# A change to a kernel

A Trainium2 kernel in raw Bass. Each change is traced through the code before it is run; then its result is given, and at the end why.

## The inputs

From the reference program:

~~~python
D_MODEL = 1024
BATCH = 1
SEQ = 256
DEPTH = 1
PLE_DIM = 256
EPS = 1e-6
GLA_HEADS = 4
GLA_DK = 128
GLA_DV = 256
GLA_QK_W = GLA_HEADS * GLA_DK
GLA_V_W = GLA_HEADS * GLA_DV
GLA_RANK = 16
GLA_TAU = 16.0
GLA_CHUNK = 64
ATT_GROUPS = ((128, 1), (512, 4), (2048, 16))
ATT_HEADS_PER_GROUP = 4
ATT_HEAD_DIM = 64
ATT_HEADS = ATT_HEADS_PER_GROUP * len(ATT_GROUPS)
ATT_W = ATT_HEADS * ATT_HEAD_DIM
ATT_OUT_W = ATT_HEADS_PER_GROUP * ATT_HEAD_DIM
ROT_DIM = ATT_HEAD_DIM // 4
ROPE_THETA = 500000.0
N_EXPERTS = 32
TOP_K = 4
D_EXPERT = D_MODEL
SWIGLU_ALPHA = 1.702
SWIGLU_LIMIT = 7.0
IN_SPLITS = (GLA_QK_W, GLA_QK_W, GLA_V_W, GLA_V_W, 2 * GLA_RANK, ATT_W, ATT_W, ATT_W, D_MODEL, D_MODEL)
IN_COLS = sum(IN_SPLITS)
kernel_name = 'hybrid_gla_dilated_moe_encoder'
_drawn_inputs = setup_inputs
def setup_inputs(seed: int = 0) -> dict:
    key = jax.random.key(seed)
    ks = jax.random.split(key, 24)
    f32 = jnp.float32
    nrm = lambda kk, shape, scale: jax.random.normal(kk, shape, f32) * scale
    gain = lambda kk, shape: 1.0 + 0.02 * jax.random.normal(kk, shape, f32)
    return {
        'x': nrm(ks[0], (BATCH, SEQ, D_MODEL), 1.0),
        'p': nrm(ks[1], (DEPTH, BATCH, SEQ, PLE_DIM), 1.0),
        'positions': jnp.tile(jnp.arange(SEQ, dtype=jnp.int32)[None, :], (BATCH, 1)),
        'norm_mix': gain(ks[2], (DEPTH, D_MODEL)),
        'w_in': nrm(ks[3], (DEPTH, D_MODEL, IN_COLS), D_MODEL ** -0.5),
        'gla_fgate_up': nrm(ks[4], (DEPTH, 2, GLA_RANK, GLA_QK_W), GLA_RANK ** -0.5),
        'gla_fgate_bias': nrm(ks[5], (DEPTH, 2, GLA_QK_W), 0.1),
        'gla_out_norm': gain(ks[6], (DEPTH, GLA_HEADS, GLA_DV)),
        'w_branch_gla': nrm(ks[7], (DEPTH, GLA_V_W, D_MODEL), GLA_V_W ** -0.5),
        'w_branch_attn': nrm(ks[8], (DEPTH, ATT_OUT_W, D_MODEL), ATT_OUT_W ** -0.5),
        'w_out': nrm(ks[9], (DEPTH, D_MODEL, D_MODEL), D_MODEL ** -0.5),
        'norm_ffn': gain(ks[10], (DEPTH, D_MODEL)),
        'router_w': nrm(ks[11], (DEPTH, D_MODEL, N_EXPERTS), D_MODEL ** -0.5),
        'router_b': nrm(ks[12], (DEPTH, N_EXPERTS), 0.01),
        'expert_w1': nrm(ks[13], (DEPTH, N_EXPERTS, D_MODEL, 2 * D_EXPERT), D_MODEL ** -0.5),
        'expert_b1': nrm(ks[14], (DEPTH, N_EXPERTS, 2 * D_EXPERT), 0.01),
        'expert_w2': nrm(ks[15], (DEPTH, N_EXPERTS, D_EXPERT, D_MODEL), D_EXPERT ** -0.5),
        'expert_b2': nrm(ks[16], (DEPTH, N_EXPERTS, D_MODEL), 0.01),
        'norm_ple': gain(ks[17], (DEPTH, D_MODEL)),
        'ple_gate_w': nrm(ks[18], (DEPTH, D_MODEL, D_MODEL), D_MODEL ** -0.5),
        'ple_proj': nrm(ks[19], (DEPTH, PLE_DIM, D_MODEL), PLE_DIM ** -0.5),
        'norm_final': gain(ks[20], (D_MODEL,)),
    }
def setup_inputs(seed=0):
    import zlib
    import numpy as np
    out = dict(_drawn_inputs(seed))
    spreads = {}
    factors = {'gla_out_norm': 3.437,
     'expert_b1': 8.0,
     'expert_b2': 8.0,
     'norm_ple': 152.118,
     'norm_final': 25.695}
    for name, (base, spread) in spreads.items():
        noise = np.random.default_rng([zlib.crc32(name.encode()), seed]).standard_normal(out[name].shape)
        drawn = base * np.exp(spread * noise) if base else spread * noise
        out[name] = jnp.asarray(drawn.astype(out[name].dtype))
    for name, factor in factors.items():
        out[name] = (out[name] * factor).astype(out[name].dtype)
    return out
~~~

## The kernel

This version passes the check below. Parts that the changes do not touch are left out, as marked.

~~~python
from contextlib import ExitStack
import math
import numpy as np
import concourse.bass as bass
from concourse import mybir
F32 = mybir.dt.float32
BF16 = mybir.dt.bfloat16
I32 = mybir.dt.int32
U32 = mybir.dt.uint32
ALU = mybir.AluOpType
ACT = mybir.ActivationFunctionType
AX = mybir.AxisListType.X
P = 128
D = 1024
SEQ = 256
NT = SEQ // P
KC = D // P
EPS = 1e-6
BANK = 512
GH, DK, DV = 4, 128, 256
RANK = 16
TAU = 16.0
CH = 64
NCH = SEQ // CH
AH, HD, GROUPS = 4, 64, 3
# ... lines 26 to 32 left out
NE, TOPK = 32, 4
# ... lines 34 to 38 left out
C_Q, C_K = 0, GH * DK
C_V = C_K + GH * DK
C_R = C_V + GH * DV
C_LOW = C_R + GH * DV
# ... lines 43 to 46 left out
SLABS = [(C_LOW, 2 * RANK, True), (C_Q, 512, True), (C_K, 512, True), (C_V, 512, False), (C_V + 512, 512, False),
# ... lines 48 to 54 left out
def build(nc, x, p, positions, norm_mix, w_in, fgate_up, fgate_bias, out_norm, w_gla, w_att, w_out, norm_ffn,
          router_w, router_b, w1, b1, w2, b2, norm_ple, ple_gate_w, ple_proj, norm_final, out):
    with ExitStack() as ctx:
        def sb(name, shape, dt=F32):
            return ctx.enter_context(nc.sbuf_tensor(name, shape, dt))
        def sem(name):
            return ctx.enter_context(nc.semaphore(name))
# ... lines 62 to 64 left out
        def at(kib, n):
            return AREA[:, kib * 256:kib * 256 + n]
# ... lines 67 to 70 left out
        W_A = slot(0, KC * D).rearrange("p (k n) -> p k n", k=KC)
# ... lines 72 to 92 left out
        X = at(0, 2048).rearrange("p (t d) -> p t d", t=NT)
        H = at(8, 2048).rearrange("p (t d) -> p t d", t=NT)
        HT = at(16, 2048).rearrange("p (k s) -> p k s", k=KC)
        QK_T = at(24, 2048)
        YT = at(24, 2048).rearrange("p (k s) -> p k s", k=KC)
        V = at(32, 2048).rearrange("p (t d) -> p t d", t=NT)
        R = at(40, 2048).rearrange("p (t d) -> p t d", t=NT)
        GA = at(48, 2048).rearrange("p (k s) -> p k s", k=KC)
        GB = at(56, 2048).rearrange("p (k s) -> p k s", k=KC)
        QKA = at(64, 3072).rearrange("p (t f) -> p t f", t=NT)
        VA = at(76, 1536).rearrange("p (t f) -> p t f", t=NT)
        AM = at(82, 1536).bitcast(I32).rearrange("p (t j) -> p t j", t=NT)
        W_B = at(88, 2048).rearrange("p (k n) -> p k n", k=2)
# ... lines 106 to 124 stand in the diff
        TRI = sb("TRI", [P, P])
        MF = sb("MF", [P, CH])
        MB = sb("MB", [P, CH])
        IOS = sb("IOS", [P, CAP])
        IO32 = sb("IO32", [P, NE])
        UB = sb("UB", [NE, D])
        VEC = slot(6, P)[0:40, :]
        COL = sb("COL", [P, 40])
        RW = sb("RW", [P, KC, NE])
        RB = sb("RB", [1, NE])
# ... lines 135 to 137 left out
        SS = sb("SS", [P, 16])
        POSI = sb("POSI", [P, NT], I32)
# ... lines 140 to 145 left out
        MX = sb("MX", [P, 4 * 8])
        LOG = sb("LOG", [P, NT, NE])
        TOP = sb("TOP", [P, NT, 8])
        TOPI = sb("TOPI", [P, NT, 8], U32)
        TOPF = sb("TOPF", [P, NT, 8])
        TW = sb("TW", [P, NT, 8])
        GATES = sb("GATES", [P, NT, NE])
        SEL = sb("SEL", [P, NT, NE])
        RANKS = sb("RANKS", [P, NT, NE])
        GATT = sb("GATT", [NE, SEQ])
        CNT = sb("CNT", [P, 1])
        CNTI = sb("CNTI", [P, 1], I32)
        SELT = sb("SELT", [P, NE], BF16)
        SELE = sb("SELE", [P, 2, CAP], BF16)
        SELI = sb("SELI", [P, 2, NE], I32)
        PS = ctx.enter_context(nc.psum_tensor("PS", [P, 8, BANK], F32))
        def bank(i, n=BANK, base=0):
            return PS[:, i, base:base + n]
# ... lines 164 to 173 stand in the diff
        vec_turned, cols_ready = sem("vec_turned"), sem("cols_ready")
        slab_done, slab_act, slab_dve, sil = sem("slab_done"), sem("slab_emptied_act"), sem("slab_emptied_dve"), sem("r_sigmoid")
        z_done, z_read, z_abs, lse_part, g_cum = sem("z_done"), sem("z_read"), sem("z_abs"), sem("z_log"), sem("g_cum")
        diff, expd, expd_used = sem("gla_diff"), sem("gla_exp"), sem("gla_exp_used")
        qt_ready, kst_ready, scores_done, st_ready = sem("qt_ready"), sem("kst_ready"), sem("gla_scores"), sem("st_ready")
        kst_turned, kstok_ready, kv_done, state_ready = sem("kst_turned"), sem("kstok_ready"), sem("kv_done"), sem("state_ready")
        o_done, o_sq, y_ready = sem("o_done"), sem("o_squares"), sem("y_ready")
        ang_ready, trig, rotated = sem("ang_ready"), sem("trig_ready"), sem("rotated")
        qka_turned, qkat_ready = sem("qka_turned"), sem("qkat_ready")
        att_s, att_masked, att_max, att_exp, att_prob = (sem(n) for n in ("att_scores", "att_masked", "att_max", "att_exp", "att_prob"))
        att_t, pt_ready, att_o, yat_ready = sem("att_turned"), sem("pt_ready"), sem("att_out"), sem("yat_ready")
        a_done, a_used, b_done, m_ready = sem("branch_a_done"), sem("branch_a_used"), sem("branch_b_done"), sem("merged")
        mix_done, x_mixed = sem("mix_done"), sem("x_mixed")
        p_turned, ptt_ready, pp_done, pp_ready = sem("p_turned"), sem("ptt_ready"), sem("pp_done"), sem("pp_ready")
        log_done, log_read, logits_max, top_exp = sem("log_done"), sem("log_read"), sem("top_ready"), sem("top_exp")
        sel_ready, rank_done, gatt_done, gatt_ready, b2_done = (sem(n) for n in ("sel_ready", "rank_done", "gatt_done", "gatt_ready", "b2_done"))
        flag_ready, b1p_ready, b2_added = sem("flag_ready"), sem("b1p_ready"), sem("b2_added")
        land = [sem(f"w_land{s}") for s in range(WSLOTS)]
        w_used = sem("w_used")
        onehot, gd_ready, tg_done, gt_ready = sem("onehot_ready"), sem("gd_ready"), sem("gd_turned"), sem("gt_ready")
        ga_done, ht_ready, hid_done, gate_in = sem("gathered"), sem("hte_ready"), sem("hid_done"), sem("gate_ready")
# ... lines 195 to 201 stand in the diff
                count[s.name] = count.get(s.name, 0) + 1
                ins.then_inc(s, 1)
                eng.wait_ge(s, count[s.name])
            return step
        def past(eng, s, n):
            if not isinstance(n, int) or n > 0:
                eng.wait_ge(s, n)
        def runtime_pass(eng, body):
            body(0)
            eng.wait_ge(flag_ready, 1)
            most = eng.value_load(CNTI[0:1, 0:1], min_val=0, max_val=SEQ)
            with eng.If(most > CAP):
                with eng.Fori(1, PASSES) as q:
                    body(q)
            eng.nop()
# ... lines 217 to 257 stand in the diff
                        eng.dma_start(RING[:, s, :], w1[0, e, s * P:(s + 1) * P, :]).then_inc(land[s], 16)
                    else:
                        eng.dma_start(RING[:, s, :].rearrange("p (a n) -> p a n", a=2),
                                      w2[0, e, (s - 8) * 2 * P:(s - 7) * 2 * P, :].rearrange("(a p) n -> p a n", p=P)
                                      ).then_inc(land[s], 16)
# ... lines 263 to 269 stand in the diff
                with eng.Fori(first, NE) as e:
                    for s in range(WSLOTS):
                        n = q * NE + e
# ... lines 273 to 275 left out
                            eng.wait_ge(oe_done, n)
                        else:
# ... lines 278 to 288 stand in the diff
            step(eng.memset(UB[:, :], 0.0), u_zero)
            step(eng.memset(IDENT[:, :], 0.0))
# ... lines 291 to 294 left out
            step(eng.affine_select(out=IDENT[:, :], in_=IDENT[:, :], compare_op=ALU.not_equal, fill=1.0, base=0,
# ... lines 296 to 298 left out
            for h in range(2):
                rows = slice(CH * h, CH * h + CH)
                step(eng.affine_select(out=MF[rows, :], in_=MF[rows, :], compare_op=ALU.is_ge, fill=0.0, base=0,
                                       pattern=[[1, CH]], channel_multiplier=-1))
                step(eng.affine_select(out=MB[rows, :], in_=MB[rows, :], compare_op=ALU.is_gt, fill=0.0, base=0,
                                       pattern=[[-1, CH]], channel_multiplier=1))
            step(eng.iota(IOS[:, :], pattern=[[1, CAP]], base=0, channel_multiplier=0, allow_small_or_imprecise_dtypes=True))
# ... lines 306 to 322 stand in the diff
                eng.wait_ge(slab_done, i + 1)
                return 2 * (i % 2)
            b = slab_banks(1)
            step(act(QK_T[:, 0:1024], pair(b), ACT.Copy, scale=float(DK) ** -0.5), slab_act)
            b = slab_banks(2)
            step(act(QK_T[:, 1024:2048], pair(b), ACT.Copy), slab_act)
            eng.wait_ge(z_done, 1)
            for c in range(8):
                ins = act(G_B0[:, c * SEQ:(c + 1) * SEQ], bank(4 + c // 2, SEQ, c % 2 * SEQ), ACT.Identity,
                          bias=COL[:, 32 + c:33 + c])
# ... lines 333 to 364 left out
            for t in range(NT):
                for h in range(GH):
                    step(act(YJUNK[:, 0:DV], PS[:, 4 + 2 * t + h // 2, h % 2 * DV:h % 2 * DV + DV], ACT.Square,
                             accum_out=SS[:, 4 + GH * t + h:5 + GH * t + h]), o_sq)
            eng.wait_ge(inv_ready, 2)
# ... lines 370 to 372 left out
            for n in range(6):
                eng.wait_ge(qka_turned, n + 1)
                step(act(QKAT[:, 2 * n:2 * n + 2, :].rearrange("p c s -> p (c s)"), bank(4 + n % 4), ACT.Copy), qkat_ready)
            def gates_a(i):
                b = slab_banks(i)
                dst = (GA, GA, GB, GB)[i - 12][:, 4 * (i % 2):4 * (i % 2) + 4, :]
                step(act(dst.rearrange("p k s -> p (k s)"), pair(b), ACT.Sigmoid), slab_act)
            def soft(h):
                for t in range(NT):
# ... lines 382 to 385 left out
                    step(act(PROB[t], SCO[t], ACT.Exp, scale=HD ** -0.5, bias=MX[:, 8 + u:9 + u],
                             accum_out=MX[:, 16 + u:17 + u]), att_exp)
# ... lines 388 to 402 left out
            pt_copy(2)
            soft(3)
# ... lines 405 to 420 stand in the diff
                act(SIG, GATE, ACT.Sigmoid, scale=ALPHA).then_inc(sig_ready, 1)
            def a_copy(n):
                eng.wait_ge(at_done, n)
                past(eng, oe_done, n - 1)
                act(AT, bank(5), ACT.Copy).then_inc(at_ready, 1)
            def out_copy(n):
                eng.wait_ge(oe_done, n)
                past(eng, sc_done, 2 * n - 2)
                act(OUTE, bank(4), ACT.Copy).then_inc(oe_ready, 1)
            def moe(q):
                def one(i):
# ... lines 432 to 435 left out
                    act(GT.rearrange("p e t s -> p (e t s)"), bank(4), ACT.Copy).then_inc(gt_ready, 1)
# ... lines 437 to 442 left out
                with eng.Fori(1, PAIRS) as i:
                    one(i)
# ... lines 445 to 456 stand in the diff
            tt, ts, stt = eng.tensor_tensor, eng.tensor_scalar, eng.scalar_tensor_tensor
            def invert(s, n):
                step(ts(s, s, 1.0 / n, EPS, ALU.mult, ALU.add))
                step(eng.reciprocal(s, s), inv_ready)
                inverted[0] += 1
                eng.wait_ge(rms_ready, inverted[0])
            inverted = [0]
            def normed(col):
                invert(SS[:, col:col + NT], D)
                for t in range(NT):
                    step(ts(H[:, t, :], X[:, t, :], SS[:, col + t:col + t + 1], None, ALU.mult), h_ready)
            def turn_copy(use, dst, col):
                for j in range(4):
                    eng.wait_ge(turned, 4 * use + j + 1)
                    step(tt(dst[:, 2 * j:2 * j + 2, :], bank(4 + j).rearrange("p (c s) -> p c s", c=2),
                            COL[:, col + 2 * j:col + 2 * j + 2].unsqueeze(2).broadcast_to([P, 2, SEQ]), ALU.mult), turn_read)
# ... lines 473 to 479 stand in the diff
            step(eng.tensor_copy(COL[:, :], bank(7, 40)), cols_ready)
            turn_copy(0, HT, 0)
            eng.wait_ge(slab_done, 1)
            step(eng.tensor_copy(LOWT[:, :], PS[0:2 * RANK, 0, 0:SEQ]), slab_dve)
            eng.wait_ge(pos_in, 16)
            step(eng.tensor_copy(POSF[:, :], POSI[:, :]))
            for v in range(2):
                step(tt(ANG[:, v, :].rearrange("p (t j) -> p t j", j=HALF), POSF[:, :].unsqueeze(2).broadcast_to([P, NT, HALF]),
# ... lines 488 to 510 left out
            for r in range(3):
                step(ts(SELT[32 * r:32 * r + 32, :], SELI[32 * r:32 * r + 32, 1, :], 0.0, None, ALU.is_equal))
# ... lines 513 to 515 left out
            step(stt(out=G_B0, in0=G_B0, scalar=0.0, in1=G_B1, op0=ALU.min, op1=ALU.subtract))
            half = GH * SEQ
# ... lines 518 to 523 stand in the diff
            two = lambda v: v.rearrange("p (d f) -> p d f", d=2)
            def difference(refs, sign):
                for d in range(2):
                    b = chunks(G_B1, d)
                    ref = b[:, :, refs[d]:refs[d] + 1].broadcast_to([P, GH * NCH, CH])
                    x0, x1 = (b, ref) if sign > 0 else (ref, b)
# ... lines 530 to 553 stand in the diff
            for t in range(NT):
                t1, t2 = heads[:, t, :, 0:HALF], heads[:, t, :, HALF:ROT]
                cos, sin = (CS[:, v, t * HALF:(t + 1) * HALF].unsqueeze(1).broadcast_to([P, 2 * AHEADS, HALF]) for v in range(2))
                rb = [b[:, t] for b in ROTB]
                step(tt(rb[0], t1, cos, ALU.mult))
                step(tt(rb[1], t2, sin, ALU.mult))
                step(tt(rb[2], t2, cos, ALU.mult))
# ... lines 561 to 590 left out
            eng.wait_ge(o_sq, 2 * GH)
# ... lines 592 to 616 left out
            def ya_copy(h):
                eng.wait_ge(att_o, h + 1)
                rows = slice(HD * (h % 2), HD * (h % 2) + HD)
                step(eng.tensor_copy(YAT[rows, h // 2, :], PS[rows, 6, 0:SEQ]), yat_ready)
            def branch_a(j):
                eng.wait_ge(a_done, j + 1)
# ... lines 623 to 632 left out
            for j in range(4):
                eng.wait_ge(b_done, j + 1)
                ga, gb = (g[:, 2 * j:2 * j + 2, :].rearrange("p c s -> p (c s)") for g in (GA, GB))
                step(tt(gb, gb, bank(j), ALU.mult))
                step(tt(ga, ga, gb, ALU.add), m_ready)
            for n in range(4):
                t, c = n // 2, n % 2
                eng.wait_ge(mix_done, n + 1)
# ... lines 641 to 669 stand in the diff
            step(tt(rk, rk, SEL[:, :, :].rearrange("p t e -> p (t e)"), ALU.mult))
# ... lines 671 to 678 stand in the diff
            def step1(ins):
                ins.then_inc(onehot, 1)
            def weigh(j, n):
                eng.wait_ge(onehot, n)
                for e in range(2):
                    ins = tt(GD[:, e, :, :].rearrange("p t (u s) -> p t u s", u=2),
                             ONEHOT[:, :, e, :].unsqueeze(2).broadcast_to([P, NT, 2, CAP]),
                             GATES[:, :, bass.ds(2 * j + e, 1)].unsqueeze(3).broadcast_to([P, NT, 2, CAP]), ALU.mult)
                ins.then_inc(gd_ready, 1)
            def gathered(j, n):
                eng.wait_ge(ga_done, n)
                eng.tensor_copy(SELE[:, :, :], SELT[:, bass.ds(2 * j, 2)].unsqueeze(2).broadcast_to([P, 2, CAP])
                                ).then_inc(sele_ready, 1)
                tt(HTE, pair(2).rearrange("p (k s) -> p k s", k=KC),
                   COL[:, 8:16].unsqueeze(2).broadcast_to([P, KC, 2 * CAP]), ALU.mult).then_inc(ht_ready, 1)
            def swiglu(n):
# ... lines 695 to 697 left out
                ts(UP, hid[:, :, 1], LIMIT, -LIMIT, ALU.min, ALU.max).then_inc(hid_read, 1)
                eng.wait_ge(hid_read, n)
                stt(out=UP, in0=UP, scalar=1.0, in1=GATE, op0=ALU.add, op1=ALU.mult).then_inc(glu_part, 1)
# ... lines 701 to 703 left out
                tt(A, UP, SIG, ALU.mult).then_inc(a_ready, 1)
            def add_x(n, t):
                eng.wait_ge(sc_done, 2 * n - 1 + t)
                tt(X[:, t, :], X[:, t, :], pair(6), ALU.add).then_inc(x_added, 1)
            def moe(q):
                first = q * PAIRS
                if not isinstance(q, int):
                    ts(IOS[:, :], IOS[:, :], float(CAP), None, ALU.add).then_inc(ios_moved, 1)
                    eng.wait_ge(ios_moved, q)
                    eng.wait_ge(tg_done, first)
                    eng.wait_ge(gd_ready, first)
# ... lines 715 to 720 stand in the diff
                        eng.wait_ge(ga_done, m + 1)
# ... lines 722 to 734 left out
                one(0, False)
# ... lines 736 to 772 stand in the diff
            eng.wait_ge(iotas, 1)
            eng.wait_ge(vec_in, 80)
            eng.transpose(bank(7, 40), VEC[:, :], IDENT[0:40, 0:40]).then_inc(vec_turned, 1)
# ... lines 776 to 785 left out
            def slab(i):
                c0, w, by_feature = SLABS[i]
                eng.wait_ge(slab_in[i % 2], 16 * (i // 2 + 1))
                if i >= 2:
                    mine, n = emptied(i - 2)
                    eng.wait_ge(slab_dve if mine else slab_act, n)
                wv = SLAB[i % 2]
                if by_feature:
                    for c in range(-(-w // P)):
                        m = min(P, w - c * P)
                        for k in range(KC):
                            ins = mm(PS[0:m, 2 * (i % 2) + c // 2, c % 2 * SEQ:c % 2 * SEQ + SEQ], wv[:, k, c * P:c * P + m],
                                     HT[:, k, :], start=k == 0, stop=k == KC - 1)
                else:
                    for t in range(NT):
                        for k in range(KC):
                            ins = mm(bank(2 * (i % 2) + t, w), HT[:, k, t * P:(t + 1) * P], wv[:, k, 0:w],
                                     start=k == 0, stop=k == KC - 1)
                ins.then_inc(slab_done, 1)
# ... lines 805 to 807 left out
            eng.wait_ge(u_in, 32)
            eng.wait_ge(slab_dve, 1)
            for c in range(8):
                ins = mm(bank(4 + c // 2, SEQ, c % 2 * SEQ), UB[:, c * P:(c + 1) * P], LOWT[:, :], start=True, stop=True)
            ins.then_inc(z_done, 1)
# ... lines 813 to 816 left out
            for d in range(2):
                for h in range(GH):
                    for c in range(NCH):
                        f = (d * GH + h) * SEQ + c * CH
                        rows = slice(c % 2 * CH, c % 2 * CH + CH)
# ... lines 822 to 834 left out
            eng.wait_ge(slab_dve, 3)
            eng.wait_ge(st_ready, 2)
            eng.wait_ge(kstok_ready, 4)
            for s in range(NCH - 1):
                for dh in range(DH):
                    d, h = dh // GH, dh % GH
                    c = s if d == 0 else NCH - 1 - s
                    rows = slice(c % 2 * CH, c % 2 * CH + CH)
# ... lines 843 to 850 left out
            for c in range(NCH):
                t, rows = c // 2, slice(c % 2 * CH, c % 2 * CH + CH)
                for h in range(GH):
                    o = PS[rows, 4 + 2 * t + h // 2, h % 2 * DV:h % 2 * DV + DV]
                    parts = [(ST[rows, h * P + t * CH:h * P + t * CH + CH], V[rows, t, h * DV:(h + 1) * DV])]
                    if c > 0:
                        parts.append((QIN[:, h * SEQ + c * CH:h * SEQ + c * CH + CH], STATE[8 * (c - 1) + h]))
                    if c < NCH - 1:
                        f = (GH + h) * SEQ + c * CH
                        parts.append((QIN[:, f:f + CH], STATE[8 * (NCH - 2 - c) + GH + h]))
                    for n, (l, r) in enumerate(parts):
# ... lines 862 to 870 stand in the diff
                if n >= 4:
                    eng.wait_ge(qkat_ready, n - 3)
                for c in range(2):
                    for t in range(NT):
                        f = (2 * n + c) * P
                        ins = eng.transpose(bank(4 + n % 4, P, c * SEQ + t * P), QKA[:, t, f:f + P], IDENT[:, :])
                ins.then_inc(qka_turned, 1)
            def scores(h):
                rows = slice(HD * (h % 2), HD * (h % 2) + HD)
# ... lines 880 to 897 left out
            def head_out(h):
                eng.wait_ge(pt_ready, NT * h + NT)
                if h == 0:
                    eng.wait_ge(slab_dve, 5)
                rows = slice(HD * (h % 2), HD * (h % 2) + HD)
# ... lines 903 to 911 left out
            def branch_a(j):
                if j % 2 == 0:
                    eng.wait_ge(slab_act, emptied(14 + j // 2)[1])
                if j == 0:
                    eng.wait_ge(wa_in, 16)
# ... lines 917 to 941 left out
            eng.wait_ge(m_ready, 4)
            eng.wait_ge(wout_in, 16)
            for n in range(4):
                t, c = n // 2, n % 2
# ... lines 946 to 966 stand in the diff
                for k in range(KC):
# ... lines 968 to 974 stand in the diff
                if t:
                    mm(o, ONES[:, :], SEL[:, 0, :], start=False, stop=True)
# ... lines 977 to 992 stand in the diff
                for k in range(KC):
                    for t in range(NT):
                        ins = mm(PS[:, 2 + k // 4, k % 4 * P:k % 4 * P + P], H[:, t, k * P:(k + 1) * P],
# ... lines 996 to 1028 left out
            def scatter(n, e, t):
                eng.wait_ge(oe_ready, n)
                past(eng, x_added, 2 * n - 2 + t)
                for h in range(2):
                    ins = mm(bank(6 + h), GT[CAP * h:CAP * h + CAP, e, t, :], OUTE[CAP * h:CAP * h + CAP, :], start=True, stop=True)
                ins.then_inc(sc_done, 1)
# ... lines 1035 to 1040 stand in the diff
                    eng.wait_ge(ht_ready, m + 1)
# ... lines 1042 to 1047 stand in the diff
                    ins.then_inc(tg_done, 1)
                    if not last:
# ... lines 1050 to 1061 left out
                one(0, False)
                with eng.Fori(1, PAIRS - 1) as i:
# ... lines 1064 to 1069 stand in the diff
            eng.wait_ge(wg_in, 16)
# ... lines 1071 to 1077 stand in the diff
        "norm_ple", "ple_gate_w", "ple_proj", "norm_final"]
def kernel(**inputs):
# ... lines 1080 to 1093 left out
~~~

## The check

Each version is built for the chip and then run in the instruction-level simulator with its race detector on. The run must end, and the outputs must be finite and agree with the reference within bounds. A version can fail by a data race, a semaphore race, a deadlock, NaN or inf, wrong values, a read of memory that it has not written, or a refusal by the build. The simulator fills memory that was never written with NaN and refuses most reads of bytes that still belong to an earlier tile.

## Change 1, to the kernel above

~~~diff
--- before.py
+++ after.py
@@ -106,19 +106,19 @@
         ROTB = [at(8 + 2 * i, 384).rearrange("p (t h j) -> p t h j", t=NT, j=HALF) for i in range(4)]
         JUNK = at(16, 2048)
         YJUNK = at(8, 2048)
-        PP = at(24, 2048).rearrange("p (t d) -> p t d", t=NT)
         W_G = at(32, KC * D).rearrange("p (k n) -> p k n", k=KC)
-        B1S = at(56, 2048)
+        B1S = at(8, 2048)
         B1P = at(64, 1024).bitcast(BF16)
         HTE = at(68, 1024).rearrange("p (k s) -> p k s", k=KC)
         GT = at(72, 512).rearrange("p (e t s) -> p e t s", e=2, t=NT)
         GD = at(74, 512).rearrange("p (e t f) -> p e t f", e=2, t=NT)
         GATE, SIG, UP = at(76, 512), at(78, 512), at(80, 512)
+        HITS = at(76, NT * TOPK * NE)
         A, AT, OUTE = at(82, 512), at(84, 512), at(86, 512)
-        PTOK = at(82, 512).rearrange("p (t d) -> p t d", t=NT)
-        PTT = at(84, 512).rearrange("p (k s) -> p k s", k=2)
-        W_P = at(88, 2048).rearrange("p (k n) -> p k n", k=2)
-        NF = at(88, 1024)
+        PTOK = at(88, 512).rearrange("p (t d) -> p t d", t=NT)
+        PTT = at(90, 512).rearrange("p (k s) -> p k s", k=2)
+        W_P = at(24, 2048).rearrange("p (k n) -> p k n", k=2)
+        NF = at(92, 1024)
         ONEHOT = sb("ONEHOT", [P, NT, 2, CAP])
         IDENT = sb("IDENT", [P, P])
         ONES = sb("ONES", [P, P])
@@ -164,10 +164,11 @@
         def pair(i):
             return PS[:, i:i + 2, :].rearrange("p b n -> p (b n)")
         dve_step, act_step, pool_step = sem("dve_step"), sem("act_step"), sem("pool_step")
-        x_in, vec_in, small_in, pos_in = sem("x_in"), sem("vec_in"), sem("small_in"), sem("pos_in")
+        x_in = [sem("x_in0"), sem("x_in1")]
+        vec_in, small_in, pos_in = sem("vec_in"), sem("small_in"), sem("pos_in")
         slab_in = [sem("slab_in0"), sem("slab_in1")]
         wa_in, wb_in, wout_in, p_in, b1_in, b2_in = (sem(n) for n in ("wa_in", "wb_in", "wout_in", "p_in", "b1_in", "b2_in"))
-        wg_in, nf_in, u_in, out_done_dma = sem("wg_in"), sem("nf_in"), sem("u_in"), sem("out_written")
+        wg_in, nf_in, u_in, out_written = sem("wg_in"), sem("nf_in"), sem("u_in"), sem("out_written")
         u_zero, consts, iotas = sem("u_zero"), sem("consts"), sem("iotas")
         squares, h_ready, turned, turn_read = sem("squares"), sem("h_ready"), sem("turned"), sem("turn_read")
         inv_ready, rms_ready = sem("inverse_ready"), sem("rms_ready")
@@ -195,7 +196,7 @@
         hid_read, glu_part, sig_ready, a_ready = sem("hid_read"), sem("glu_part"), sem("sig_ready"), sem("a_ready")
         at_done, at_ready, oe_done, oe_ready = sem("a_turned"), sem("at_ready"), sem("expert_out"), sem("oute_ready")
         sc_done, x_added, pleg_done, ple_sig = sem("scattered"), sem("x_added"), sem("ple_gate_done"), sem("ple_sig")
-        fin_ready, x_final, sele_ready, ios_moved = sem("fin_ready"), sem("x_final"), sem("sele_ready"), sem("ios_moved")
+        gates_ready, fin_ready, x_final, sele_ready, ios_moved = sem("gates_ready"), sem("fin_ready"), sem("x_final"), sem("sele_ready"), sem("ios_moved")
         def steps(eng, own):
             count = {}
             def step(ins, s=own):
@@ -217,41 +218,34 @@
         block = ctx.enter_context(nc.Block())
         @block.sync
         def _(eng):
-            eng.dma_start(X, x[0].rearrange("(t p) d -> p t d", p=P)).then_inc(x_in, 16)
+            for t in range(NT):
+                eng.dma_start(X[:, t, :], x[0, t * P:(t + 1) * P, :]).then_inc(x_in[t], 16)
             def load_slab(i):
                 c0, w, _ = SLABS[i]
                 if i >= 2:
                     eng.wait_ge(slab_done, i - 1)
                 eng.dma_start(SLAB[i % 2][:, :, 0:w], w_in[0, :, c0:c0 + w].rearrange("(k p) n -> p k n", p=P)
                               ).then_inc(slab_in[i % 2], 16)
-            load_slab(0)
-            load_slab(1)
-            for i, v in enumerate((norm_mix[0], norm_ffn[0], norm_ple[0], out_norm[0].rearrange("a b -> (a b)"),
-                                   fgate_bias[0].rearrange("a b -> (a b)"))):
-                eng.dma_start(VEC[8 * i:8 * i + 8, :], v.rearrange("(k p) -> k p", p=P)).then_inc(vec_in, 16)
-            with nc.allow_non_contiguous_dma(reason="256 positions"):
-                eng.dma_start(POSI[:, :], positions[0].rearrange("(t p) -> p t", p=P)).then_inc(pos_in, 16)
-            eng.wait_ge(u_zero, 1)
-            for d in range(2):
-                eng.dma_start(UB[RANK * d:RANK * d + RANK, 512 * d:512 * d + 512], fgate_up[0, d]).then_inc(u_in, 16)
-            eng.dma_start(RW[:, :, :], router_w[0].rearrange("(k p) n -> p k n", p=P)).then_inc(small_in, 16)
-            eng.dma_start(RB[:, :], router_b).then_inc(small_in, 16)
+            for i in range(12):
+                load_slab(i)
             eng.dma_start(W_B, w_att[0].rearrange("(k p) n -> p k n", p=P)).then_inc(wb_in, 16)
-            for i in range(2, len(SLABS)):
+            eng.wait_ge(z_done, 1)
+            eng.dma_start(UB[:, :], b2[0]).then_inc(b2_in, 16)
+            load_slab(12)
+            eng.wait_ge(o_sq, 2 * GH)
+            for r in range(3):
+                eng.dma_start(B1S[32 * r:32 * r + 32, :], b1[0]).then_inc(b1_in, 16)
+            eng.wait_ge(y_ready, 8)
+            eng.dma_start(W_A, w_gla[0].rearrange("(k p) n -> p k n", p=P)).then_inc(wa_in, 16)
+            for i in range(13, len(SLABS)):
                 load_slab(i)
-                if i == 12:
-                    eng.wait_ge(y_ready, 8)
-                    eng.dma_start(W_A, w_gla[0].rearrange("(k p) n -> p k n", p=P)).then_inc(wa_in, 16)
             eng.wait_ge(slab_done, len(SLABS))
             eng.dma_start(W_OUT, w_out[0].rearrange("(k p) n -> p k n", p=P)).then_inc(wout_in, 16)
-            eng.wait_ge(z_done, 1)
-            eng.dma_start(UB[:, :], b2[0]).then_inc(b2_in, 16)
+            eng.wait_ge(a_done, 4)
+            eng.dma_start(W_P, ple_proj[0].rearrange("(k p) n -> p k n", p=P)).then_inc(p_in, 16)
             eng.wait_ge(b_done, 4)
-            eng.dma_start(W_P, ple_proj[0].rearrange("(k p) n -> p k n", p=P)).then_inc(p_in, 16)
             eng.dma_start(PTOK, p[0, 0].rearrange("(t p) d -> p t d", p=P)).then_inc(p_in, 16)
-            eng.wait_ge(m_ready, 4)
-            for r in range(3):
-                eng.dma_start(B1S[32 * r:32 * r + 32, :], b1[0]).then_inc(b1_in, 16)
+            eng.dma_start(NF, norm_final.rearrange("(a n) -> a n", a=1).to_broadcast([P, D])).then_inc(nf_in, 16)
             def load_expert(e, slots):
                 for s in slots:
                     if s < 8:
@@ -263,7 +257,6 @@
             load_expert(0, range(0, 8))
             eng.wait_ge(mix_done, 4)
             load_expert(0, range(8, WSLOTS))
-            eng.wait_ge(b1p_ready, 3)
             eng.dma_start(W_G, ple_gate_w[0].rearrange("(k p) n -> p k n", p=P)).then_inc(wg_in, 16)
             def experts(q):
                 first = 1 if isinstance(q, int) else 0
@@ -278,11 +271,10 @@
                             eng.wait_ge(w_used, (n - 1) * (WSLOTS - 2) + (s + 1 if s < 7 else s))
                         load_expert(e, [s])
             runtime_pass(eng, experts)
-            eng.wait_ge(pp_ready, 1)
-            eng.dma_start(NF, norm_final.rearrange("(a n) -> a n", a=1).to_broadcast([P, D])).then_inc(nf_in, 16)
-            eng.wait_ge(fin_ready, 1)
-            eng.dma_start(out[0].rearrange("(t p) d -> p t d", p=P), X).then_inc(out_done_dma, 16)
-            eng.wait_ge(out_done_dma, 16)
+            for t in range(NT):
+                eng.wait_ge(fin_ready, t + 1)
+                eng.dma_start(out[0, t * P:(t + 1) * P, :], X[:, t, :]).then_inc(out_written, 16)
+            eng.wait_ge(out_written, 16 * NT)
         @block.gpsimd
         def _(eng):
             step = steps(eng, pool_step)
@@ -306,17 +298,37 @@
             step(eng.iota(IO32[:, :], pattern=[[1, NE]], base=0, channel_multiplier=0, allow_small_or_imprecise_dtypes=True))
             step(eng.iota(IOT, pattern=[[-P, NT], [1, SEQ]], base=0, channel_multiplier=-1))
             step(eng.iota(SELI[:, 0, :], pattern=[[-1, NE]], base=NE, channel_multiplier=1), iotas)
+            eng.wait_ge(b1_in, 48)
+            eng.wait_ge(qka_turned, 6)
+            step(eng.memset(B1P, 0.0))
+            for r in range(3):
+                rows = slice(32 * r, 32 * r + 32)
+                for part in range(r + 1):
+                    step(eng.tensor_copy(B1P[rows, :], B1S[rows, :]), b1p_ready if part == r else pool_step)
+                    if part < r:
+                        step(eng.tensor_tensor(B1S[rows, :], B1S[rows, :], B1P[rows, :], ALU.subtract))
         @block.scalar
         def _(eng):
             step = steps(eng, act_step)
             act = eng.activation
             def sum_squares(col, junk, n):
                 for t in range(NT):
+                    if n == 1:
+                        eng.wait_ge(x_in[t], 16)
                     step(act(junk[:, t * D:(t + 1) * D], X[:, t, :], ACT.Square, accum_out=SS[:, col + t:col + t + 1]), squares)
                 eng.wait_ge(inv_ready, n)
                 step(act(SS[:, col:col + NT], SS[:, col:col + NT], ACT.Sqrt), rms_ready)
-            eng.wait_ge(x_in, 16)
+            for i, v in enumerate((norm_mix[0], norm_ffn[0], norm_ple[0], out_norm[0].rearrange("a b -> (a b)"),
+                                   fgate_bias[0].rearrange("a b -> (a b)"))):
+                eng.dma_start(VEC[8 * i:8 * i + 8, :], v.rearrange("(k p) -> k p", p=P)).then_inc(vec_in, 16)
             sum_squares(0, JUNK, 1)
+            with nc.allow_non_contiguous_dma(reason="256 positions"):
+                eng.dma_start(POSI[:, :], positions[0].rearrange("(t p) -> p t", p=P)).then_inc(pos_in, 16)
+            eng.wait_ge(u_zero, 1)
+            for d in range(2):
+                eng.dma_start(UB[RANK * d:RANK * d + RANK, 512 * d:512 * d + 512], fgate_up[0, d]).then_inc(u_in, 16)
+            eng.dma_start(RW[:, :, :], router_w[0].rearrange("(k p) n -> p k n", p=P)).then_inc(small_in, 16)
+            eng.dma_start(RB[:, :], router_b).then_inc(small_in, 16)
             eng.wait_ge(ang_ready, 1)
             step(act(CS[:, :, :], ANG[:, :, :], ACT.Sin), trig)
             def slab_banks(i):
@@ -405,16 +417,12 @@
             pt_copy(3)
             eng.wait_ge(x_mixed, 4)
             sum_squares(2, JUNK, 3)
+            eng.wait_ge(logits_max, 1)
+            for t in range(NT):
+                ins = act(TW[:, t, 0:TOPK], TOP[:, t, 0:TOPK], ACT.Exp, bias=MX[:, t:t + 1], accum_out=MX[:, 2 + t:3 + t])
+            step(ins, top_exp)
             eng.wait_ge(p_turned, 1)
             step(act(PTT.rearrange("p k s -> p (k s)"), bank(0), ACT.Copy), ptt_ready)
-            eng.wait_ge(pp_done, 1)
-            for t in range(NT):
-                ins = act(PP[:, t, :], pair(2 * t), ACT.Copy)
-            step(ins, pp_ready)
-            eng.wait_ge(logits_max, 1)
-            for t in range(NT):
-                ins = act(TW[:, t, 0:TOPK], TOP[:, t, 0:TOPK], ACT.Exp, bias=MX[:, t:t + 1], accum_out=MX[:, 2 + t:3 + t])
-            step(ins, top_exp)
             def sigmoid(n):
                 eng.wait_ge(gate_in, n)
                 past(eng, a_ready, n - 1)
@@ -445,12 +453,15 @@
             runtime_pass(eng, moe)
             eng.wait_ge(x_final, 1)
             sum_squares(12, YJUNK, 4)
-            for n in range(4):
-                t, c = n // 2, n % 2
-                eng.wait_ge(pleg_done, n + 1)
-                step(act(H[:, t, c * 512:c * 512 + 512], bank(n), ACT.Sigmoid), ple_sig)
-            eng.wait_ge(x_final, 2)
-            sum_squares(14, YJUNK, 5)
+            for t in range(NT):
+                for c in range(2):
+                    n = 2 * t + c
+                    eng.wait_ge(pleg_done, n + 1)
+                    step(act(H[:, t, c * 512:c * 512 + 512], bank(4 + n), ACT.Sigmoid), ple_sig)
+                eng.wait_ge(x_final, 2 + t)
+                step(act(H[:, t, :], X[:, t, :], ACT.Square, accum_out=SS[:, 14 + t:15 + t]), squares)
+                eng.wait_ge(inv_ready, 5 + t)
+                step(act(SS[:, 14 + t:15 + t], SS[:, 14 + t:15 + t], ACT.Sqrt), rms_ready)
         @block.vector
         def _(eng):
             step = steps(eng, dve_step)
@@ -473,7 +484,8 @@
             for j in range(HALF):
                 ins = eng.memset(INVF[:, j:j + 1], float(np.float32(THETA) ** np.float32(-2.0 * j / ROT)))
             step(ins)
-            eng.wait_ge(x_in, 16)
+            for t in range(NT):
+                eng.wait_ge(x_in[t], 16)
             eng.wait_ge(squares, 2)
             normed(0)
             eng.wait_ge(vec_turned, 1)
@@ -518,6 +530,12 @@
             step(eng.tensor_tensor_scan(G_B1[:, 0:half], RESET, G_B0[:, 0:half], 0.0, ALU.mult, ALU.add))
             step(eng.tensor_tensor_scan(G_B1[:, 2 * half - 1:half - 1:-1], RESET, G_B0[:, 2 * half - 1:half - 1:-1],
                                         0.0, ALU.mult, ALU.add), g_cum)
+            def empty_to(i, dst):
+                eng.wait_ge(slab_done, i + 1)
+                w = SLABS[i][1]
+                for t in range(NT):
+                    ins = eng.tensor_copy(dst[:, t, :], bank(2 * (i % 2) + t, w))
+                step(ins, slab_dve)
             chunks = lambda v, d: v[:, d * half:(d + 1) * half].rearrange("p (c i) -> p c i", i=CH)
             q2 = QK_T[:, 0:half].unsqueeze(1).broadcast_to([P, 2, half])
             k2 = QK_T[:, half:2 * half].unsqueeze(1).broadcast_to([P, 2, half])
@@ -530,24 +548,18 @@
                     ins = tt(chunks(G_D, d), x0, x1, ALU.subtract)
                 step(ins, diff)
             difference((CH // 2 - 1, CH // 2), 1)
+            empty_to(3, V[:, :, 0:512])
             eng.wait_ge(slab_act, 2)
             eng.wait_ge(expd, 1)
             step(tt(two(QT_), two(G_E), q2, ALU.mult), expd_used)
             eng.wait_ge(expd, 2)
             step(tt(two(KT_), two(G_B0), k2, ALU.mult), qt_ready)
             difference((CH - 1, 0), -1)
+            empty_to(4, V[:, :, 512:1024])
             eng.wait_ge(expd, 3)
             step(tt(two(QIN), two(G_E), q2, ALU.mult), expd_used)
             eng.wait_ge(expd, 4)
             step(tt(two(KST), two(G_B0), k2, ALU.mult), kst_ready)
-            def empty_to(i, dst):
-                eng.wait_ge(slab_done, i + 1)
-                w = SLABS[i][1]
-                for t in range(NT):
-                    ins = eng.tensor_copy(dst[:, t, :], bank(2 * (i % 2) + t, w))
-                step(ins, slab_dve)
-            empty_to(3, V[:, :, 0:512])
-            empty_to(4, V[:, :, 512:1024])
             eng.wait_ge(trig, 1)
             eng.wait_ge(slab_act, 5)
             heads = QKA.rearrange("p t (h e) -> p t h e", e=HD)
@@ -641,29 +653,26 @@
                 xv = X[:, t, c * 512:c * 512 + 512]
                 step(tt(xv, xv, bank(4 + n), ALU.add), x_mixed)
             eng.wait_ge(squares, 4)
+            eng.wait_ge(b1p_ready, 3)
             normed(2)
             turn_copy(2, HT, 8)
             eng.wait_ge(log_done, 1)
-            step(eng.tensor_copy(LOG[:, :, :].rearrange("p t e -> p (t e)"), bank(0, NT * NE)))
+            step(eng.tensor_copy(LOG[:, :, :].rearrange("p t e -> p (t e)"), bank(0, NT * NE)), log_read)
             for t in range(NT):
                 step(eng.max(TOP[:, t, :], LOG[:, t, :]))
                 step(eng.max_index(TOPI[:, t, :], TOP[:, t, :], LOG[:, t, :]))
             step(eng.tensor_copy(TOPF[:, :, :], TOPI[:, :, :]))
             step(ts(MX[:, 0:NT], TOP[:, :, 0], -1.0, None, ALU.mult), logits_max)
+            four = [P, NT, TOPK, NE]
+            hit = HITS.rearrange("p (t k e) -> p t k e", t=NT, k=TOPK)
+            step(tt(hit, IO32[:, :].unsqueeze(1).unsqueeze(1).broadcast_to(four),
+                    TOPF[:, :, 0:TOPK].unsqueeze(3).broadcast_to(four), ALU.is_equal))
+            step(eng.reduce_sum(SEL[:, :, :], HITS.rearrange("p (t k e) -> p t e k", t=NT, k=TOPK), AX), sel_ready)
             eng.wait_ge(top_exp, 1)
             step(eng.reciprocal(MX[:, 4:4 + NT], MX[:, 2:2 + NT]))
-            for t in range(NT):
-                step(ts(TW[:, t, 0:TOPK], TW[:, t, 0:TOPK], MX[:, 4 + t:5 + t], None, ALU.mult))
-                for k in range(TOPK):
-                    idx, w = TOPF[:, t, k:k + 1], TW[:, t, k:k + 1]
-                    if k == 0:
-                        step(ts(GATES[:, t, :], IO32[:, :], idx, w, ALU.is_equal, ALU.mult))
-                        step(ts(SEL[:, t, :], IO32[:, :], idx, None, ALU.is_equal))
-                    else:
-                        step(ts(RANKS[:, t, :], IO32[:, :], idx, w, ALU.is_equal, ALU.mult))
-                        step(tt(GATES[:, t, :], GATES[:, t, :], RANKS[:, t, :], ALU.add))
-                        step(stt(out=SEL[:, t, :], in0=IO32[:, :], scalar=idx, in1=SEL[:, t, :], op0=ALU.is_equal, op1=ALU.add),
-                             sel_ready if k == TOPK - 1 else dve_step)
+            step(tt(TW[:, :, 0:TOPK], TW[:, :, 0:TOPK], MX[:, 4:4 + NT].unsqueeze(2).broadcast_to([P, NT, TOPK]), ALU.mult))
+            step(tt(hit, hit, TW[:, :, 0:TOPK].unsqueeze(3).broadcast_to(four), ALU.mult))
+            step(eng.reduce_sum(GATES[:, :, :], HITS.rearrange("p (t k e) -> p t e k", t=NT, k=TOPK), AX), gates_ready)
             eng.wait_ge(rank_done, 1)
             rk = RANKS[:, :, :].rearrange("p t e -> p (t e)")
             step(ts(rk, bank(1, NT * NE), 1.0, None, ALU.add))
@@ -671,8 +680,6 @@
             step(ts(rk, rk, -1.0, None, ALU.add))
             step(eng.reduce_max(CNT[:, :], bank(1, NE, NT * NE), AX))
             step(eng.tensor_copy(CNTI[:, :], CNT[:, :]), flag_ready)
-            eng.wait_ge(gatt_done, 1)
-            step(eng.tensor_copy(GATT[:, :], PS[0:NE, 2, 0:SEQ]), gatt_ready)
             def choose(j):
                 step1(tt(ONEHOT[:, :, :, :], IOS[:, :].unsqueeze(1).unsqueeze(1).broadcast_to([P, NT, 2, CAP]),
                          RANKS[:, :, bass.ds(2 * j, 2)].unsqueeze(3).broadcast_to([P, NT, 2, CAP]), ALU.is_equal))
@@ -715,6 +722,14 @@
                 choose(0)
                 weigh(0, first + 1)
                 gathered(0, first + 1)
+                if isinstance(q, int):
+                    eng.wait_ge(gatt_done, 1)
+                    step(eng.tensor_copy(GATT[:, :], PS[0:NE, 0, 0:SEQ]), gatt_ready)
+                    for n in range(4):
+                        t, c = n // 2, n % 2
+                        eng.wait_ge(b2_done, n + 1)
+                        xv = X[:, t, c * 512:c * 512 + 512]
+                        step(tt(xv, xv, bank(4 + n), ALU.add), b2_added)
                 def one(i, last):
                     m = first + i
                     if not last:
@@ -736,37 +751,22 @@
                 with eng.Fori(1, PAIRS - 1) as i:
                     one(i, False)
                 one(PAIRS - 1, True)
-            eng.wait_ge(b1_in, 48)
-            step(eng.memset(B1P, 0.0))
-            for r in range(3):
-                rows = slice(32 * r, 32 * r + 32)
-                for part in range(r + 1):
-                    step(eng.tensor_copy(B1P[rows, :], B1S[rows, :]), b1p_ready if part == r else dve_step)
-                    if part < r:
-                        step(tt(B1S[rows, :], B1S[rows, :], B1P[rows, :], ALU.subtract))
-            for n in range(4):
-                t, c = n // 2, n % 2
-                eng.wait_ge(b2_done, n + 1)
-                xv = X[:, t, c * 512:c * 512 + 512]
-                step(tt(xv, xv, bank(4 + n), ALU.add), b2_added)
             runtime_pass(eng, moe)
             step(eng.memset(CNT[:, :], 0.0), x_final)
             eng.wait_ge(squares, 6)
             normed(12)
             turn_copy(3, HT, 16)
-            for n in range(4):
-                t, c = n // 2, n % 2
-                cols = slice(c * 512, c * 512 + 512)
-                eng.wait_ge(ple_sig, n + 1)
-                step(tt(H[:, t, cols], H[:, t, cols], PP[:, t, cols], ALU.mult))
-                step(tt(X[:, t, cols], X[:, t, cols], H[:, t, cols], ALU.add))
-            step(eng.memset(CNT[:, :], 0.0), x_final)
-            eng.wait_ge(squares, 8)
             eng.wait_ge(nf_in, 16)
-            invert(SS[:, 14:14 + NT], D)
-            for t in range(NT):
-                ins = stt(out=X[:, t, :], in0=X[:, t, :], scalar=SS[:, 14 + t:15 + t], in1=NF, op0=ALU.mult, op1=ALU.mult)
-            ins.then_inc(fin_ready, 1)
+            for t in range(NT):
+                for c in range(2):
+                    n = 2 * t + c
+                    cols = slice(c * 512, c * 512 + 512)
+                    eng.wait_ge(ple_sig, n + 1)
+                    step(tt(H[:, t, cols], H[:, t, cols], bank(n), ALU.mult))
+                    step(tt(X[:, t, cols], X[:, t, cols], H[:, t, cols], ALU.add), x_final if c else dve_step)
+                eng.wait_ge(squares, 7 + t)
+                invert(SS[:, 14 + t:15 + t], D)
+                step(stt(out=X[:, t, :], in0=X[:, t, :], scalar=SS[:, 14 + t:15 + t], in1=NF, op0=ALU.mult, op1=ALU.mult), fin_ready)
         @block.tensor
         def _(eng):
             mm = eng.matmul
@@ -862,9 +862,9 @@
                         ins = mm(o, l, r, start=n == 0, stop=n == len(parts) - 1)
             ins.then_inc(o_done, 1)
             slab(11)
+            slab(12)
             eng.wait_ge(y_ready, 8)
             turn(1, R)
-            slab(12)
             eng.wait_ge(rotated, 2)
             eng.wait_ge(turn_read, 8)
             for n in range(6):
@@ -946,21 +946,9 @@
                 for k in range(KC):
                     ins = mm(bank(4 + n), GA[:, k, t * P:(t + 1) * P], W_OUT[:, k, c * 512:c * 512 + 512], start=k == 0, stop=k == KC - 1)
                 ins.then_inc(mix_done, 1)
-            eng.wait_ge(p_in, 32)
-            for c in range(2):
-                for t in range(NT):
-                    ins = eng.transpose(bank(0, P, c * SEQ + t * P), PTOK[:, t, c * P:(c + 1) * P], IDENT[:, :])
-            ins.then_inc(p_turned, 1)
-            eng.wait_ge(ptt_ready, 1)
-            for t in range(NT):
-                for c in range(2):
-                    for k in range(2):
-                        ins = mm(bank(2 * t + c), PTT[:, k, t * P:(t + 1) * P], W_P[:, k, c * 512:c * 512 + 512], start=k == 0, stop=k == 1)
-            ins.then_inc(pp_done, 1)
             eng.wait_ge(h_ready, 4)
             turn(2, H)
             eng.wait_ge(turn_read, 12)
-            eng.wait_ge(pp_ready, 1)
             eng.wait_ge(small_in, 32)
             for t in range(NT):
                 o = bank(0, NE, t * NE)
@@ -968,7 +956,13 @@
                     mm(o, HT[:, k, t * P:(t + 1) * P], RW[:, k, :], start=k == 0, stop=False)
                 ins = mm(o, ONES[0:1, :], RB[:, :], start=False, stop=True)
             ins.then_inc(log_done, 1)
-            eng.wait_ge(sel_ready, NT)
+            eng.wait_ge(p_in, 32)
+            eng.wait_ge(log_read, 1)
+            for c in range(2):
+                for t in range(NT):
+                    ins = eng.transpose(bank(0, P, c * SEQ + t * P), PTOK[:, t, c * P:(c + 1) * P], IDENT[:, :])
+            ins.then_inc(p_turned, 1)
+            eng.wait_ge(sel_ready, 1)
             for t in range(NT):
                 o = bank(1, NE, t * NE)
                 mm(o, TRI[:, :], SEL[:, t, :], start=True, stop=t == 0)
@@ -977,16 +971,6 @@
             for t in range(NT):
                 ins = mm(bank(1, NE, NT * NE), ONES[:, :], SEL[:, t, :], start=t == 0, stop=t == NT - 1)
             ins.then_inc(rank_done, 1)
-            for t in range(NT):
-                ins = eng.transpose(PS[0:NE, 2, t * P:(t + 1) * P], GATES[:, t, :], IDENT[:, :])
-            ins.then_inc(gatt_done, 1)
-            eng.wait_ge(gatt_ready, 1)
-            eng.wait_ge(b2_in, 16)
-            for n in range(4):
-                t, c = n // 2, n % 2
-                mm(bank(4 + n), GATT[:, t * P:(t + 1) * P], UB[:, c * 512:c * 512 + 512], start=True, stop=True).then_inc(b2_done, 1)
-            eng.wait_ge(b1p_ready, 3)
-            eng.wait_ge(b2_added, 4)
             def gather(n):
                 eng.wait_ge(onehot, n)
                 past(eng, ht_ready, n - 1)
@@ -1035,6 +1019,19 @@
             def moe(q):
                 first = q * PAIRS
                 gather(first + 1)
+                if isinstance(q, int):
+                    eng.wait_ge(gates_ready, 1)
+                    for t in range(NT):
+                        ins = eng.transpose(PS[0:NE, 0, t * P:(t + 1) * P], GATES[:, t, :], IDENT[:, :])
+                    ins.then_inc(gatt_done, 1)
+                    eng.wait_ge(gatt_ready, 1)
+                    eng.wait_ge(b2_in, 16)
+                    for n in range(4):
+                        t, c = n // 2, n % 2
+                        mm(bank(4 + n), GATT[:, t * P:(t + 1) * P], UB[:, c * 512:c * 512 + 512], start=True, stop=True
+                           ).then_inc(b2_done, 1)
+                    eng.wait_ge(b1p_ready, 3)
+                    eng.wait_ge(ptt_ready, 1)
                 def one(i, last):
                     m = first + i
                     n = 2 * m
@@ -1042,6 +1039,8 @@
                     hidden(n + 1, 0)
                     eng.wait_ge(gd_ready, m + 1)
                     past(eng, oe_ready, n)
+                    if isinstance(m, int):
+                        eng.wait_ge(b2_added, 4)
                     for e in range(2):
                         for t in range(NT):
                             ins = eng.transpose(bank(4, P, (2 * e + t) * P), GD[:, e, t, :], IDENT[:, :])
@@ -1064,6 +1063,11 @@
                     one(i, False)
                 one(PAIRS - 1, True)
             runtime_pass(eng, moe)
+            eng.wait_ge(p_in, 32)
+            for t in range(NT):
+                for c in range(2):
+                    for k in range(2):
+                        mm(bank(2 * t + c), PTT[:, k, t * P:(t + 1) * P], W_P[:, k, c * 512:c * 512 + 512], start=k == 0, stop=k == 1)
             eng.wait_ge(h_ready, 6)
             turn(3, H)
             eng.wait_ge(turn_read, 16)
@@ -1071,7 +1075,7 @@
             for n in range(4):
                 t, c = n // 2, n % 2
                 for k in range(KC):
-                    ins = mm(bank(n), HT[:, k, t * P:(t + 1) * P], W_G[:, k, c * 512:c * 512 + 512], start=k == 0, stop=k == KC - 1)
+                    ins = mm(bank(4 + n), HT[:, k, t * P:(t + 1) * P], W_G[:, k, c * 512:c * 512 + 512], start=k == 0, stop=k == KC - 1)
                 ins.then_inc(pleg_done, 1)
 _INS = ["x", "p", "positions", "norm_mix", "w_in", "gla_fgate_up", "gla_fgate_bias", "gla_out_norm", "w_branch_gla",
         "w_branch_attn", "w_out", "norm_ffn", "router_w", "router_b", "expert_w1", "expert_b1", "expert_w2", "expert_b2",
~~~

### Trace

1. The hunks in order.
- Buffers: `B1S` goes to 8-16 KiB, `HITS` is new at 76, `PTOK` 88, `PTT` 90, `W_P` 24, `NF` 92; `PP` is gone.
- Semaphores: `x_in` becomes two, `out_done_dma` is renamed `out_written`, and `gates_ready` is new.
- Sync: small loads leave; b2, b1, `W_P`, `PTOK`, `NF` loads are reordered; the output is split by t.
- Pool: takes over the `B1P` build.
- Scalar: issues the small DMAs, puts `top_exp` ahead of the `PTT` copy, and has a new tail.
- Vector: earlier `empty_to`; `b1p_ready` wait; gates built through `HITS`; `GATT` and b2 adds go into pass 0; new tail reading banks 0-3.
- Tensor: slab 12 earlier; p transposes after the logits; gate transpose moved from bank 2 to bank 0 and into `moe(0)`; PP matmuls moved to the end; ple gate in banks 4-7.

2. Split x. Each half has its own semaphore, each waited to 16 by scalar (`if n == 1`) and by vector. Output: `fin_ready` reaches t+1 after the `stt` of that t, and the final wait is 32 for two DMAs. Both close.

3. Scalar DMAs. `vec_in` gets 5x16 = 80, as waited. The `UB` parts follow `u_zero`, and `u_in` 32 is waited in full. `small_in` gets 32. Could scalar block vector? `sum_squares(0, JUNK, 1)` waits only for `inv_ready` 1, which vector gives after `squares` 2. No cycle appears. The b2 load over `UB` follows `z_done`, after the last read of the old contents.

4. `B1S` at 8-16 overlaps `H`, `ROTB` and `YJUNK`. Its load waits for `o_sq` 8, the last of the eight `YJUNK` writes. Are the `ROTB` accesses finished by then? `YJUNK` shared those bytes in the passing version; the join between rotation and the squares is in lines left out (561-590, 333-364). The next `H` write is `normed(2)`, which follows `wait_ge(b1p_ready, 3)`. Increments: r=0 part 0, r=1 part 1, r=2 part 2, so 3, the last being the last `B1S` read.

5. Pool's `B1P` covers 64-68, inside `QKA`. The lines `wait_ge(b1_in, 48)` and `wait_ge(qka_turned, 6)` cover three DMAs and all six transpose groups. Operands are SBUF only, legal for GpSimd, and each step waits for the previous one.

6. `W_P` at 24-32 covers `YT`; `a_done` 4 follows its last matmul. `PTOK` and `NF` lie in `W_B` and follow `b_done` 4. `PTT` at 90-92 is written after `p_turned`, which follows `p_in` 32, hence also `b_done` 4. `W_G` at 32-64 follows `mix_done` 4, and `B1S` is no longer inside it. `HITS` takes 256 words, 76-77, over `VA`, whose readers precede branch B. All of these hold.

7. Earlier `empty_to(3)`, `empty_to(4)` and `slab(12)`. Does tensor reach slabs 3 and 4 before waiting for `qt_ready` or `kst_ready`? Lines 813-816 are left out. Does the emptying of slab 10 precede the `turn_copy` of y? Lines 592-616 are left out. Neither can be decided from the print; both remain a modest deadlock risk.

8. Router. Tensor writes logits in bank 0, and vector copies them with `log_read`. Tensor waits `log_read` 1 before the p transposes into `bank(0, P, c * SEQ + t * P)`, all 512 columns. Then `p_turned`. `sel_ready` is 1 with a single increment, and the ranks go in bank 1. `HITS` [P,2,4,32] reduces over k into [P,2,32]; the broadcasts agree.

9. Who reads bank 0 next? Scalar: `step(ins, top_exp)`, then `wait_ge(p_turned, 1)`, then `act(PTT..., bank(0), ACT.Copy)` with `ptt_ready`. Who writes it next? In `moe(0)`: `gather(first + 1)`, `wait_ge(gates_ready, 1)`, `eng.transpose(PS[0:NE, 0, t * P:(t + 1) * P], ...)`, which is bank 0, partitions 0-31, columns 0-255. Does anything order that write after scalar's read?

10. Candidate one: tensor's own `wait_ge(ptt_ready, 1)`. It stands after the b2 matmuls and after `b1p_ready`, so after the gate transposes. Candidate two: `gates_ready`. Vector gives it after `wait_ge(top_exp, 1)`, but scalar increments `top_exp` before the `PTT` copy, so this chain ends before the read. Candidate three: `onehot` 1 in `gather`. Vector reaches `choose(0)` through `rank_done`, from tensor, and waits for no later scalar signal on the way. `past(eng, ht_ready, 0)` waits for nothing. `gatt_ready` and `b2_in` come after the transposes. `flag_ready` is awaited only after `body(0)`.

11. So the scalar read of bank 0 and the tensor write of bank 0 have only p_turned → read and top_exp → write as edges, with none between them. In the earlier version the gate transpose used bank 2, and tensor waited for `ptt_ready` and `pp_ready` before the logits. The Trainium skill's PSUM page says engines touching the same bank × quadrant must be guarded by semaphores, since the hardware does not arbitrate. Usual timing would finish the copy early, but no wait enforces it.

12. Remaining places in pass 0. `gather` uses banks 2-3 and bank 1's rank readers precede `choose`. b2 writes banks 4-7 after `turn_read` 12; `one(0, False)` has integer m, so `b2_added` 4 precedes the bank 4 transposes. Vector order `choose`, `weigh`, `gathered`, `GATT` copy, adds matches tensor order, so there is no cycle. `hidden` in banks 0-1 follows `ptt_ready` and `gatt_ready`.

13. Tail. PP matmuls go to banks 0-3 after the passes; the hidden reads precede `a_ready`, and the banks 2-3 reads precede `ht_ready`. Bank `4 + n` follows `turn_read` 16. Vector's read of `bank(n)` follows `ple_sig`, hence `pleg_done`, issued after PP on TensorE, whose matmuls complete in program order. `x_final` runs 1, 2, 3; `squares` 6, 7, 8; `inv_ready` 4, 5, 6. Scalar's junk write into `H[:, t, :]` follows vector's read through `x_final`. `tt` with one PSUM input is legal.

14. Weighing: the bank 0 pair of steps 9-11 is unordered on every schedule, visible in printed lines, and a detector that looks for ordering should report it. The hidden-order deadlocks of step 7 are only possible. The forecast is a data race on PSUM bank 0 between scalar's `PTT` copy and tensor's gate transpose.

Verdict before the run: it fails with a data race (chance of passing: 14 in 100).

### Result

The version failed with a data race.

~~~text
PsumBankConflict: PSUM bank conflict (core 0): PE WRITE(PS) and the earlier Activation READ(PS) both use PSUM bank 0, partitions 0-31, and nothing orders them: the earlier instruction is Activation instruction #88 and engine PE is only synchronized with Activation instructions through #87.
Prior Instruction I-624 : ACT Activation wait:S[p_turned]>=1 out=[dt.float32@AREA_set+23040:[[24576, 128], [1, 512]]] in=[dt.float32@PS_set:[[4096, 128], [1, 512]], 0, 1, 0] func=ActivationFunctionType.Copy  update:S[ptt_ready]++1
Current Instruction I-2672 :  PE Matmult wait:S[gates_ready]>=1 out=[dt.float32@PS_set:[[4096, 32], [1, 128]]] in=[dt.float32@IDENT_set:[[128, 128], [1, 128]], dt.float32@GATES_set:[[64, 128], [1, 32]]] start_tensor_calc=True stop_tensor_calc=True is_transpose=True tile_size=(128, 32) tile_position=(0, 0) 
~~~

## Trying a fix

Steps 9-11 found this: I-624, Activation #88, is the `PTT` copy reading bank 0 after `p_turned`; I-2672 is the PE gate transpose held only by `gates_ready`, hence Activation through #87. The existing `ptt_ready` wait must stand before that transpose, keeping bank 0.

~~~diff
--- before.py
+++ after.py
@@ -1021,4 +1021,5 @@
                 gather(first + 1)
                 if isinstance(q, int):
+                    eng.wait_ge(ptt_ready, 1)
                     eng.wait_ge(gates_ready, 1)
                     for t in range(NT):
@@ -1032,5 +1033,4 @@
                            ).then_inc(b2_done, 1)
                     eng.wait_ge(b1p_ready, 3)
-                    eng.wait_ge(ptt_ready, 1)
                 def one(i, last):
                     m = first + i
~~~

With `ptt_ready` 1 ahead of the gate transposes, TensorE writes bank 0 only after the scalar copy has completed. Scalar needs only `top_exp` and `p_turned` for that copy, both available before `moe(0)` blocks, so no cycle arises and no count changes. The remaining risk is a second fault in the pass or the new tail, hidden by the first stop; the printed tail orders its banks and its `H` writes, so passing is likely. Chance of passing: 83 in 100.

The patched version passed the check.

The patch cures the fault: the run confirms, in the simulator only and not on a chip, that `ptt_ready` orders the copy before the gate transposes. The forecast's "needs only `top_exp` and `p_turned`" is wrong: scalar raises `top_exp` itself, after waiting for `logits_max`. Vector raises `logits_max` before its own `moe(0)`, so no cycle arises all the same. Its view that the printed tail orders the banks leaned partly on left-out reads of the hidden banks.

## Why change 1 failed

The deciding rule is the PSUM page's: accesses of two engines to one bank × quadrant need a semaphore order. By that page an overlap on the chip raises `PSUM_COLLISION`, and the colliding read mostly gets wrong data. A write landing before the read would also replace p data. Whether timing meets this on a chip was not run.

In the first kernel the gate transposes used bank 2, tensor had waited for `ptt_ready` before the matmuls into banks 0-3, and scalar raised `top_exp` only after the `PTT` copy.

The trace in hindsight. Steps 9 to 11 decided it: they tested `ptt_ready`, `gates_ready` and `onehot` one by one and saw that the `top_exp` edge ends before the copy. Step 3's "waits only for `inv_ready` 1" is false: `sum_squares(0, JUNK, 1)` also waits for both `x_in` semaphores, which the sync loads raise without vector, so its conclusion stands. Steps 4 and 7 rested in part on left-out lines (the rotation before the squares, and the waits around slabs 3, 4 and 10), step 6 on the left-out lines that raise `a_done` and `b_done`, and step 13 on hidden reads that are not all printed. The patched version keeps those orders unchanged, so its pass settles these doubts for the simulator: the possible deadlock of step 7 does not occur there. It settles nothing about a chip.

To carry over. When a change moves a PSUM write to another bank, moves a wait later or raises a semaphore earlier, find the last access to the same bank and quadrants on each other engine. Check that a semaphore raised on that access's completion, or by work ordered after it, is awaited before the new write, directly or through a chain of waits; one raised just before the access does not count.
